# A change to a kernel

A Trainium2 kernel in raw Bass. Each change is traced through the code before it is run; then its result is given, and at the end why.

## The inputs

From the reference program:

~~~python
D_MODEL = 2048
BATCH = 1
SEQ = 256
DEPTH = 2
CHUNK = 64
NORM_EPS = 1e-6
MLSTM_HEADS = 4
MLSTM_DQK = 128
MLSTM_DV = 256
GATE_SOFTCAP = 15.0
RET_HEADS = 4
RET_DK = 256
RET_DV = 256
ROPE_BASE = 10000.0
GDN_QK_HEADS = 16
GDN_V_HEADS = 32
GDN_DK = 128
GDN_DV = 128
CONV_WIDTH = 4
D_FF = -(-8 * D_MODEL // (3 * 256)) * 256
MLSTM_QK_W = MLSTM_HEADS * MLSTM_DQK
MLSTM_V_W = MLSTM_HEADS * MLSTM_DV
RET_QK_W = RET_HEADS * RET_DK
RET_V_W = RET_HEADS * RET_DV
L0_SPLITS = [MLSTM_QK_W, MLSTM_QK_W, MLSTM_V_W, MLSTM_V_W, 2 * MLSTM_HEADS,
             RET_QK_W, RET_QK_W, RET_V_W, RET_V_W]
L0_IN_W = sum(L0_SPLITS)
L0_MIX_W = MLSTM_V_W + RET_V_W
GDN_QK_W = GDN_QK_HEADS * GDN_DK
GDN_V_W = GDN_V_HEADS * GDN_DV
GDN_CONV_C = 2 * GDN_QK_W + GDN_V_W
L1_SPLITS = [GDN_CONV_C, GDN_V_W, GDN_V_HEADS, GDN_V_HEADS]
L1_IN_W = sum(L1_SPLITS)
kernel_name = 'hybrid_mlstm_retention_gdn_trunk'
_drawn_inputs = setup_inputs
def setup_inputs(seed: int = 0) -> dict:
    key = jax.random.key(seed)
    ks = jax.random.split(key, 32)
    f32 = jnp.float32
    def dense(k, fan_in, fan_out):
        return jax.random.normal(k, (fan_in, fan_out), f32) * (fan_in ** -0.5)
    def gain(k, n):
        return 1.0 + 0.02 * jax.random.normal(k, (n,), f32)
    x = jax.random.normal(ks[0], (BATCH, SEQ, D_MODEL), f32)
    positions = jnp.broadcast_to(jnp.arange(SEQ, dtype=jnp.int32)[None, :], (BATCH, SEQ))
    i_bias = 0.1 * jax.random.normal(ks[1], (MLSTM_HEADS,), f32)
    f_bias = jnp.linspace(3.0, 6.0, MLSTM_HEADS, dtype=f32) + 0.1 * jax.random.normal(ks[2], (MLSTM_HEADS,), f32)
    dt = jnp.exp(jax.random.uniform(ks[3], (GDN_V_HEADS,), f32, minval=math.log(1e-3), maxval=math.log(1e-1)))
    return {
        'x': x,
        'positions': positions,
        'l0_norm_mix': gain(ks[4], D_MODEL),
        'l0_w_in': dense(ks[5], D_MODEL, L0_IN_W),
        'l0_gate_bias': jnp.concatenate([i_bias, f_bias]),
        'l0_mlstm_norm': gain(ks[6], MLSTM_V_W),
        'l0_w_out': dense(ks[7], L0_MIX_W, D_MODEL),
        'l0_norm_ffn': gain(ks[8], D_MODEL),
        'l0_w_gate': dense(ks[9], D_MODEL, D_FF),
        'l0_w_up': dense(ks[10], D_MODEL, D_FF),
        'l0_w_down': dense(ks[11], D_FF, D_MODEL),
        'l1_norm_mix': gain(ks[12], D_MODEL),
        'l1_w_in': dense(ks[13], D_MODEL, L1_IN_W),
        'l1_conv_w': jax.random.normal(ks[14], (CONV_WIDTH, GDN_CONV_C), f32) * (CONV_WIDTH ** -0.5),
        'l1_a_log': jnp.log(jax.random.uniform(ks[15], (GDN_V_HEADS,), f32, minval=1.0, maxval=16.0)),
        'l1_dt_bias': dt + jnp.log(-jnp.expm1(-dt)),
        'l1_gdn_norm': gain(ks[16], GDN_DV),
        'l1_w_out': dense(ks[17], GDN_V_W, D_MODEL),
        'l1_norm_ffn': gain(ks[18], D_MODEL),
        'l1_w_gate': dense(ks[19], D_MODEL, D_FF),
        'l1_w_up': dense(ks[20], D_MODEL, D_FF),
        'l1_w_down': dense(ks[21], D_FF, D_MODEL),
        'final_norm': gain(ks[22], D_MODEL),
    }
def setup_inputs(seed=0):
    import zlib
    import numpy as np
    out = dict(_drawn_inputs(seed))
    spreads = {}
    factors = {'l0_mlstm_norm': 6.029,
     'l0_norm_ffn': 3.506,
     'l1_norm_mix': 3.893,
     'l1_gdn_norm': 6.219,
     'l1_norm_ffn': 14.561,
     'final_norm': 8.017}
    for name, (base, spread) in spreads.items():
        noise = np.random.default_rng([zlib.crc32(name.encode()), seed]).standard_normal(out[name].shape)
        drawn = base * np.exp(spread * noise) if base else spread * noise
        out[name] = __import__('jax').numpy.asarray(drawn.astype(out[name].dtype))
    for name, factor in factors.items():
        out[name] = (out[name] * factor).astype(out[name].dtype)
    return out
~~~

## The kernel

This version passes the check below. Parts that the changes do not touch are left out, as marked.

~~~python
from contextlib import ExitStack
import numpy as np
import concourse.bass as bass
from concourse import mybir
F32 = mybir.dt.float32
F32R = mybir.dt.float32r
I32 = mybir.dt.int32
ALU = mybir.AluOpType
ACT = mybir.ActivationFunctionType
AX = mybir.AxisListType
P = 128
SEQ, D = 256, 2048
M = SEQ // P
KT = D // P
FF = -(-8 * D // (3 * 256)) * 256
FKT = FF // P
NB = 512
# ... lines 18 to 22 left out
CW = 4
ROUNDS = 4
LEAF = 32
# ... lines 26 to 46 left out
def shape_constants():
# ... lines 48 to 59 left out
    i, half = np.arange(LEAF)[None, :, None], np.arange(LEAF // 2)[None, None, :]
    parity = (np.arange(P) % LEAF // (LEAF // 2))[:, None, None]
    put("leaf_eye", (i == 2 * half + parity).reshape(P, -1))
# ... lines 63 to 71 left out
PHASES = [("l0a", KT // 2, 4), ("l0b", KT // 2, 2), ("l0c", KT // 2, 8), ("out0", KT // 2, 4), ("gu0", KT // 2, 2 * FF // NB),
          ("dn0", FKT // 2, 4), ("l1", KT // 2, 24), ("out1", KT, 4),
          ("gu1", KT // 2, 2 * FF // NB), ("dn1", FKT // 2, 4)]
UNIT0, BLOCK0, UPB = {}, {}, {}
_u = _b = 0
for _name, _upb, _nb in PHASES:
    UNIT0[_name], BLOCK0[_name], UPB[_name] = _u, _b, _upb
# ... lines 79 to 117 left out
def build(nc, A, out):
    with ExitStack() as ctx:
        def sb(name, shape, dt=F32):
            return ctx.enter_context(nc.sbuf_tensor(name, shape, dt))
        def sem(name):
            return ctx.enter_context(nc.semaphore(name))
# ... lines 124 to 126 left out
        x = sb("x", [P, M, D])
        xs = sb("xs", [P, M, NB])
# ... lines 129 to 136 left out
        rstd = sb("rstd", [P, M])
        epsc = sb("epsc", [P, 2])
        gate_t = sb("gate_t", [P, 10, 64])
# ... lines 140 to 175 left out
        prod = xs
# ... lines 177 to 200 left out
        St = xs[:, :, :].rearrange("p m (h n) -> p (m h) n", n=P)
# ... lines 202 to 210 left out
        fgain = nc.alloc_sbuf_tensor_at("fgain", [P, D], F32, offset=hT_at)
# ... lines 212 to 220 left out
        acc_read = [sem(f"acc_read{i}") for i in range(2)]
        consts_in = sem("consts_in")
# ... lines 223 to 225 left out
        xs_copied = sem("xs_copied")
# ... lines 227 to 257 left out
        root_set = sem("root_set")
        a_set = sem("a_set")
        et_set = sem("et_set")
        diag_set = sem("diag_set")
        leaf_set = sem("leaf_set")
        tt_zero = sem("tt_zero")
        tt_in = sem("tt_in")
        t_in = sem("t_in")
        k_tail_set = sem("k_tail_set")
        lev_psum = sem("lev_psum")
        lev_copy = sem("lev_copy")
        lev_sub = sem("lev_sub")
        end_psum = sem("end_psum")
        end_act = sem("end_act")
        end_dve = sem("end_dve")
        o_sq = sem("o_sq")
        o_mean = sem("o_mean")
        o_root = sem("o_root")
        o_normed = sem("o_normed")
        o_stored = sem("o_stored")
        o_loaded = [sem(f"o_loaded{r}") for r in range(ROUNDS - 1)]
        gated = sem("gated")
# ... lines 280 to 287 stand in the diff
        NORM_OF = {"out0": 1, "dn0": 2, "out1": 3, "dn1": 4}
        def l0_slots(mixer, w):
            if w in L0_SLOTS:
                next(mixer)
        def rounds(gdn, u):
            for r in range(ROUNDS):
                if 0 <= u - ROUND_AT[r] < ROUND_SLOTS:
                    gdn(r, u - ROUND_AT[r])
        tokens = lambda c: slice(c * P, (c + 1) * P)
        head = lambda h: slice(h * P, (h + 1) * P)
        flat = lambda t: t.rearrange("p a b -> p (a b)")
        quarter = lambda b: slice(b * LEAF, (b + 1) * LEAF)
        small = lambda slot, a, n: gate_t[:, slot, a:a + n]
        of_round = lambda slot, r, c: gate_t[:, slot, 32 * c + HV * r:32 * c + HV * r + HV]
        conv_tile = lambda r, b: (QKH + HQ * r, 2 * QKH + HV * r, HQ * r, 2 * QKH + HV * r + 4)[b]
        conv_out = (qkT[:, 4:8], vT, qkT[:, 0:4], vT)
        block = ctx.enter_context(nc.Block())
        @block.sync
        def _(sp):
            def unit(w, u, j, col):
                sp.wait_ge(lo_done, u - (SLOTS - 1))
                sp.dma_start(wraw[:, j % SLOTS, :].rearrange("p (k n) -> p k n", k=2),
                             col_block(w, col)[:, 2 * j:2 * j + 2, :]).then_inc(raw_in[j % SLOTS], 16)
            def first_unit(w, col, j):
                sp.dma_start(wraw[:, j, :].rearrange("p (k n) -> p k n", k=2),
                             col_block(w, col)[:, 2 * j:2 * j + 2, :]).then_inc(raw_in[j], 16)
            def phase(name, n_body, lo, hi, cols, tiles=range(64)):
                upb = UPB[name]
                with sp.Fori(lo, hi) as i:
                    for b, (wt, col) in enumerate(cols(i)):
                        for j in range(upb):
                            u = UNIT0[name] + (i * n_body + b) * upb + j
                            sp.wait_ge(lo_done, u - (SLOTS - 1))
                            s = (b * upb + j) % SLOTS
                            sp.dma_start(wraw[:, s, :].rearrange("p (k n) -> p k n", k=2),
                                         col_block(wt, col)[:, tiles[2 * j]:tiles[2 * j] + 2, :]).then_inc(raw_in[s], 16)
            def gate_columns(w, col, layer):
                sp.dma_start(gw_raw[layer][:].rearrange("p (k n) -> p k n", k=KT),
                             w.rearrange("(k p) n -> p k n", p=P)[:, :, col:col + GW[layer]]).then_inc(gw_in, 16)
            sp.dma_start(const[:, 0:P], A["shape_constants"][:, 0:P]).then_inc(first_in, 16)
            sp.dma_start(gains[:], A["gains"].rearrange("p (n k) -> p n k", n=4)).then_inc(first_in, 16)
            def first_x(n):
                sp.dma_start(x[:, :, n * NB:(n + 1) * NB], A["x"].rearrange("a (m p) n -> p (a m) n", p=P)[:, :, n * NB:(n + 1) * NB]
# ... lines 331 to 342 left out
            sp.dma_start(const[:, P:], A["shape_constants"][:, P:]).then_inc(consts_in, 16)
            sp.dma_start(gate_t[:, 9, 0:2].bitcast(I32), A["positions"]
                         ).then_inc(consts_in, 16)
            sp.dma_start(gate_t[:, 8, 0:8], A["l0_gate_bias"].rearrange("(a n) -> a n", a=1).to_broadcast([P, 8])
                         ).then_inc(consts_in, 16)
            sp.dma_start(mnorm[:], A["l0_mlstm_norm"].rearrange("(a n) -> a n", a=1).to_broadcast([P, MH * MDV])
                         ).then_inc(consts_in, 16)
# ... lines 350 to 358 left out
            phase("out0", 2, 0, 2, lambda i: [(A["l0_w_out"], i * 2 * NB + b * NB) for b in range(2)])
            phase("gu0", 2, 0, FF // NB, lambda i: [(A["l0_w_gate"], i * NB), (A["l0_w_up"], i * NB)])
            phase("dn0", 2, 0, 2, lambda i: [(A["l0_w_down"], i * 2 * NB + b * NB) for b in range(2)])
            l1_cols = [c for r in range(ROUNDS) for c in (2048 + 512 * r, 4096 + 1024 * r, 512 * r, 4096 + 1024 * r + NB)]
            l1_cols += [8192 + NB * n for n in range(2 * ROUNDS)]
            for b, col in enumerate(l1_cols):
                if b == 1:
                    sp.wait_ge(unit_used, UNIT0["l1"])
                    gate_columns(w1, L1_GATES, 1)
                    sp.dma_start(gnorm[:], A["l1_gdn_norm"].rearrange("(n a) -> n a", a=1)).then_inc(l1_const, 16)
                    sp.dma_start(conv_w[:], A["conv"].rearrange("p (c w) -> p c w", w=CW)).then_inc(l1_const, 16)
                    for n, g in enumerate(("l1_a_log", "l1_dt_bias")):
                        sp.dma_start(gate_t[:, 8, 32 * n:32 * n + 32], A[g].rearrange("(a n) -> a n", a=1).to_broadcast([P, 32])
                                     ).then_inc(l1_const, 16)
                for j in range(UPB["l1"]):
                    unit(w1, UNIT0["l1"] + b * UPB["l1"] + j, j, col)
            phase("out1", 2, 0, 2, lambda i: [(A["l1_w_out"], i * 2 * NB + b * NB) for b in range(2)], OUT1_W)
            phase("gu1", 2, 0, FF // NB, lambda i: [(A["l1_w_gate"], i * NB), (A["l1_w_up"], i * NB)])
            down1 = lambda i: [(A["l1_w_down"], i * 2 * NB + b * NB) for b in range(2)]
            phase("dn1", 2, 0, 1, down1)
            sp.wait_ge(unit_used, UNIT0["dn1"])
# ... lines 380 to 389 stand in the diff
                with pool.Fori(0, 2) as i:
                    for b in range(2):
                        pool.wait_ge(acc_read[b], i + (BLOCK0[name] // 2 + 1))
                        nc.gpsimd.tensor_copy(x[:, :, bass.ds(i * 2 * NB + b * NB, NB)], xs[:]).then_inc(xs_copied, 1)
            def decay_rows(r):
                for c in range(M):
                    nc.gpsimd.tensor_tensor(lam[:, c], C["after"].unsqueeze(1).to_broadcast([P, HV, P]),
                                            of_round(1, r, c).unsqueeze(2).to_broadcast([P, HV, P]), ALU.mult
                                            ).then_inc(lam_set, 1)
            def gdn(r):
                pool.wait_ge(a_set, D_AT(r, 1))
                nc.gpsimd.memset(TT[:], 0.0).then_inc(tt_zero, 1)
                pool.wait_ge(eat_psum, D_AT(r, 1))
                nc.gpsimd.memset(T[:], 0.0)
                pool.wait_ge(leaf_set, LEAF_AT(r, "T"))
                for b in range(3):
                    pool.drain()
                    a = nc.gpsimd.tensor_copy(T[quarter(b), :, :, quarter(b)].rearrange("p c h j -> p (c h) j"), leaf_T[quarter(b), :, :])
                a.then_inc(t_in, 1)
                pool.wait_ge(lev_psum, LEVEL_PSUM(r, "q64_0"))
                pool.wait_ge(tok_copy, TOK_AT(r, K))
                nc.gpsimd.tensor_tensor(k_tail[:].rearrange("p (k e) n -> p k e n", e=2),
                                        k_tok[:, 0, :].rearrange("p (k n) -> p k n", n=P).unsqueeze(2).to_broadcast([P, HQ, 2, P]),
                                        of_round(5, r, 0).rearrange("p (k e) -> p k e", e=2).unsqueeze(3).to_broadcast([P, HQ, 2, P]),
                                        ALU.mult).then_inc(k_tail_set, 1)
                if r < ROUNDS - 1:
                    pool.wait_ge(lev_psum, LEVEL_PSUM(r, "TT64_1"))
                    decay_rows(r + 1)
                    pool.wait_ge(o_normed, r + 1)
                    pool.dma_start(o_dram[:, r * HV * GD:(r + 1) * HV * GD].rearrange("(m p) n -> p m n", p=P), o_r[:]
                                   ).then_inc(o_stored, 16)
            keep_x("out0")
            keep_x("dn0")
            pool.wait_ge(gate_step, GATE_AT["log1p"])
            decay_rows(0)
# ... lines 425 to 431 stand in the diff
                wh = whi[:, slot, kk * NB:(kk + 1) * NB]
                for m in range(M):
                    tok = slice(m * P, (m + 1) * P)
                    nc.tensor.matmul(pair[m], hi[:, k, tok], wh, start=first, stop=False)
                    nc.tensor.matmul(pair[m], lo[:, k, tok], wh, start=False, stop=False)
            def lo_products(pair, k, k_last, hi, slot, kk):
                wl = wlo[:, slot, kk * NB:(kk + 1) * NB]
                for m in range(M):
                    mm = nc.tensor.matmul(pair[m], hi[:, k, m * P:(m + 1) * P], wl, start=False, stop=k_last)
                return mm
            def gemm_block(name, base_u, base_b, hi, lo, slot0, parity, midway=None, fresh=False, between=None, tiles=range(64)):
                upb = UPB[name]
                if not fresh:
                    pe.wait_ge(acc_read[parity], base_b)
                for j in range(upb):
                    pair = [acc[parity][:, m, :] for m in range(M)]
                    slot = (slot0 + j) % SLOTS
                    pe.wait_ge(hi_done, base_u + (j + 1))
                    for kk in range(2):
                        hi_products(pair, tiles[2 * j] + kk, hi, lo, slot, kk, j == 0 and kk == 0)
                    pe.wait_ge(lo_done, base_u + (j + 1))
                    for kk in range(2):
# ... lines 454 to 481 left out
            def body(name, i, n_body, hi, lo, midways, fresh=(), between=None, tiles=range(64)):
                for b in range(n_body):
                    upb = UPB[name]
                    gemm_block(name, i * (n_body * upb) + (UNIT0[name] + b * upb),
                               i * (n_body // 2) + (BLOCK0[name] + b) // 2, hi, lo, b * upb, b % 2,
                               midways[b], b in fresh, between, tiles)
            xs_tile = lambda m, t: xs[:, m, t * P:(t + 1) * P]
            prod_tile = lambda m, t: prod[:, m, t * P:(t + 1) * P]
            def residual_phase(name, hi, lo, transposed, tiles=range(64), last_f=None, between=None):
                done = 4 * (NORM_OF[name] - 1)
                def xt(i, b):
                    def f():
                        pe.wait_ge(acc_read[1 - b], i + (BLOCK0[name] // 2 + b))
# ... lines 495 to 502 left out
            def last_x_block(name):
                def between(w):
                    if w == 1:
                        pe.wait_ge(acc_read[1], BLOCK0[name] // 2 + 2)
                        transposes(xs_tile, aux[0], 4).then_inc(xt_ready, 1)
                    if w == 5:
                        pe.wait_ge(xlo_done, 4 * (NORM_OF[name] + 1))
                return between
            def ffn(name, after, n0):
                def tr(i):
                    def f():
                        pe.wait_ge(acc_read[1], i + BLOCK0[name] // 2)
                        if n0 or not isinstance(i, int) or i > 1:
# ... lines 516 to 518 left out
                body(name, 0, 2, hT_hi, hT_lo, [None, None], between=last_x_block(after))
# ... lines 520 to 525 left out
            def projected(blocks):
                for b in range(2):
                    pe.wait_ge(acc_read[b], blocks // 2)
            def l0_mixer():
                pe.wait_ge(consts_in, 16 * 4)
# ... lines 531 to 593 left out
            def gdn_gates():
                pe.wait_ge(gate_step, GATE_AT["log1p"])
                la = gate_t[:, 1, :]
                nc.tensor.matmul(aux4[2][:, 0:64], C["upto"], la, start=True, stop=True)
                nc.tensor.matmul(aux4[3][:, 0:64], C["after"], la, start=True, stop=True).then_inc(gate_step, 1)
            def gdn(r, s):
                def conv_transposes(b, to):
                    pe.wait_ge(acc_read[b % 2], (BLOCK0["l1"] + 4 * r + b) // 2 + 1)
# ... lines 602 to 769 left out
            last_x = last_x_block("dn0")
# ... lines 771 to 798 left out
            residual_phase("dn1", fT_hi, fT_lo, False, last_f=last_f[0], between=last_f[1])
        @block.scalar
        def _(act):
            def body(name, i, n_body, hook):
                upb = UPB[name]
                for b in range(n_body):
                    for j in range(upb):
# ... lines 806 to 808 left out
                        if not (isinstance(i, int) and i * n_body * upb + UNIT0[name] + w < SLOTS):
                            act.wait_ge(unit_used, i * (n_body * upb) + (UNIT0[name] + w - SLOTS + 1))
                        nc.scalar.activation(whi[:, s, :], wraw[:, s, :], ACT.Copy).then_inc(hi_done, 1)
                        hook(i, b, j)
            def gate_hi(layer):
                act.wait_ge(gw_in, 16 * (layer + 1))
                nc.scalar.activation(gw_hi[layer][:], gw_raw[layer][:], ACT.Copy).then_inc(gw_hi_done, 1)
            def gates_copy(layer):
                act.wait_ge(gw_used, layer + 1)
                w = GW[layer]
                nc.scalar.activation(gates_T[layer][0:w, :], aux4[2][0:w, 0:SEQ], ACT.Copy).then_inc(gates_out, 1)
            def copy_out(name, n, parity, dst, func=ACT.Copy):
                act.wait_ge(unit_used, n * UPB[name] + (UNIT0[name] + UPB[name]))
                for m in range(M):
                    a = nc.scalar.activation(dst(m), acc[parity][:, m, :], func, scale=rstd[:, m:m + 1])
                return a.then_inc(acc_read[parity], 1)
            def root(norm):
                act.wait_ge(mean_done, norm + 1)
                nc.scalar.activation(rms[:], mean[:], ACT.Sqrt, bias=epsc[:, 0:1], scale=1.0 / D).then_inc(rms_done, 1)
                act.wait_ge(rstd_done, norm + 1)
            def squares_of(n, src):
                for m in range(M):
                    a = nc.scalar.activation(aux[1][:, m * NB:(m + 1) * NB], src(m), ACT.Square,
                                             accum_out=ssq[:, m, bass.ds(n, 1)])
                return a
            def x_hi(norm, n, xt):
                act.wait_ge(xt_ready, n + (4 * norm + 1))
                for t in range(4):
                    a = nc.scalar.activation(hT_hi[:, bass.ds(n * 4 + t, 1), :].rearrange("p a b -> p (a b)"),
                                             xt[:, t * SEQ:(t + 1) * SEQ], ACT.Copy,
                                             scale=gains[:, norm, bass.ds(n * 4 + t, 1)])
                return a
            def x_block(norm, n, src):
                a = squares_of(n, src)
                if norm < 4:
                    a = x_hi(norm, n, aux[0])
                a.then_inc(xhi_done, 1)
            def residual_phase(name, first_block=lambda j: None):
                norm = NORM_OF[name]
                def hook(i, b, j):
                    if isinstance(i, int) and i == 0 and b == 0:
                        first_block(j)
                    if j == 7 and not (b == 0 and isinstance(i, int) and i == 0):
                        n = i * 2 + (b - 1)
                        act.drain()
                        act.wait_ge(acc_read[1 - b], i + (BLOCK0[name] // 2 + b))
                        x_block(norm, n, lambda m: xs[:, m, :])
# ... lines 856 to 858 left out
            def last_x_block(name):
                act.drain()
                act.wait_ge(acc_read[1], BLOCK0[name] // 2 + 2)
                x_block(NORM_OF[name], 3, lambda m: xs[:, m, :])
            def ffn(name, after, n0):
                def f_hi(i):
                    act.wait_ge(ft_ready, i + n0)
                    nc.scalar.activation(fT_hi[:, bass.ds(i * 4 - 4, 4), :].rearrange("p a b -> p (a b)"), aux[1][:, :], ACT.Copy
                                         ).then_inc(fhi_done, 1)
                def hook(i, b, j):
                    first = isinstance(i, int) and i == 0
                    if first and b == 0 and j == 3:
                        last_x_block(after)
                    if first and b == 0 and j == 4:
                        root(NORM_OF[after])
                    if b == 1 and j == 3:
                        if not (first and n0 == 0):
                            act.wait_ge(acc_read[1], i + BLOCK0[name] // 2)
# ... lines 877 to 890 left out
            def head_squares(base, h, to):
                for m in range(M):
                    nc.scalar.activation(aux4[1][:, m * 256:(m + 1) * 256], pr[:, m, base + h * 256:base + (h + 1) * 256],
                                         ACT.Square, accum_out=gate_t[:, 9, to + h * 2 + m:to + h * 2 + m + 1])
            def head_rms(at):
                act.drain()
                return nc.scalar.activation(gate_t[:, 9, 8:16], gate_t[:, 9, at:at + 8], ACT.Sqrt, bias=epsc[:, 0:1], scale=1.0 / 256)
            def l0_mixer():
                l0("pos")
                done(nc.scalar.activation(cs[:].rearrange("p a b c -> p (a b c)"), ang[:].rearrange("p a b c -> p (a b c)"), ACT.Sin))
                for i in range(2 * M):
# ... lines 902 to 905 left out
                    done(nc.scalar.activation(dst[:, :, m * P:(m + 1) * P], aux[i % 2][:, :].rearrange("p (a b) -> p a b", b=P), ACT.Copy))
                yield
                g8 = gate_t[:, 0, 0:16]
                l0("gates")
                done(nc.scalar.activation(g8, g8, ACT.Tanh, scale=1.0 / SOFTCAP))
                l0("cap")
                done(nc.scalar.activation(gate_t[:, 2, 0:8], gate_t[:, 2, 0:8], ACT.Exp, scale=-1.0))
                yield
                l0("m_tr")
                nc.scalar.activation(qmT[:, :, :].rearrange("p a b -> p (a b)"), aux[0][:, :], ACT.Copy)
                done(nc.scalar.activation(kmT[:, :, :].rearrange("p a b -> p (a b)"), aux[1][:, :], ACT.Copy))
                for h in range(RH):
# ... lines 918 to 920 left out
                    done(nc.scalar.activation(pr[:, :, VR + h * RD:VR + (h + 1) * RD], aux4[2].rearrange("p (m n) -> p m n", m=M), ACT.Copy))
                    act.drain()
                    head_squares(VR, h, 24)
                for h in range(MH):
# ... lines 925 to 929 left out
                    nc.scalar.activation(p_sb[:, 0:P], d_sb[:, 0:P], ACT.Exp, bias=gate_t[:, 5, 0:1])
                    nc.scalar.activation(p_sb[:, P:3 * P], d_sb[:, P:3 * P], ACT.Exp, bias=gate_t[:, 5, 1:2])
                    done(nc.scalar.activation(gate_t[:, 5, 2:4], gate_t[:, 5, 0:2], ACT.Exp))
# ... lines 933 to 935 left out
                    done(nc.scalar.activation(st_sb[:], aux4[0][:, 0:3 * P], ACT.Copy))
# ... lines 937 to 942 left out
                for g in range(4):
# ... lines 944 to 949 left out
                    done(nc.scalar.activation(mixT_hi[:, 4 * g:4 * g + 4, :].rearrange("p a b -> p (a b)"), aux[g % 2][:, :], ACT.Copy))
            def pr_out(name, i, b):
                first = {"l0a": QR, "l0b": QM, "l0c": VR}[name]
                copy_out(name, i * 2 + (b - 1), (b + 1) % 2, lambda m: pr[:, m, bass.ds(i * 2 * NB + (first + (b - 1) * NB), NB)],
                         ACT.Silu if name == "l0c" and b > 6 else ACT.Copy)
            def hook_a(i, b, j):
                first = isinstance(i, int) and i == 0
# ... lines 957 to 994 left out
            def gdn_gates():
                act.wait_ge(l1_const, 16 * 4)
                act.wait_ge(gate_step, GATE_AT["raw"])
                nc.scalar.activation(gate_t[:, 2, :], gate_t[:, 2, :], ACT.Exp, scale=-1.0)
                nc.scalar.activation(gate_t[:, 8, 0:32], gate_t[:, 8, 0:32], ACT.Exp)
                nc.scalar.activation(gate_t[:, 0, :], gate_t[:, 0, :], ACT.Sigmoid).then_inc(gate_step, 1)
                yield
                act.wait_ge(gate_step, GATE_AT["sums"])
                nc.scalar.activation(gate_t[:, 4, :], aux4[2][:, 0:64], ACT.Exp)
                nc.scalar.activation(gate_t[:, 5, :], aux4[3][:, 0:64], ACT.Exp).then_inc(gate_step, 1)
            def gdn(r, s):
                def tap(b):
                    act.wait_ge(conv_tr, TOK_AT(r, b))
                    for t in range(4):
                        w = conv_tile(r, b) + t
                        a = nc.scalar.activation(conv_out[b][:, t, :], aux[0][:, t * SEQ:(t + 1) * SEQ], ACT.Copy,
                                                 scale=conv_w[:, w, CW - 1:CW])
# ... lines 1012 to 1023 left out
                def turned(c):
                    act.wait_ge(eat_psum, D_AT(r, c))
                    nc.scalar.activation(ET[:, c].rearrange("p h n -> p (h n)"), aux[1][:, :], ACT.Copy).then_inc(et_copy, 1)
                def value_rows(b):
                    act.wait_ge(tok_tr, TOK_AT(r, b))
                    for c in range(M):
                        for h in range(4):
                            n = HV * c + 4 * (b == V1) + h
                            a = nc.scalar.activation(v_tok[int(b == V1)][:, c, h, :], aux[0][:, c * NB + h * P:c * NB + (h + 1) * P], ACT.Copy,
                                                     scale=small(3, n, 1))
                    a.then_inc(tok_copy, 1)
                def level_copy(step, dst, rows, cols):
                    for c in range(M):
                        act.wait_ge(lev_psum, LEVEL_PSUM(r, f"{step}_{c}"))
                        nc.scalar.activation(dst[0:rows, c].rearrange("p h n -> p (h n)"), aux[1][0:rows, c * NB:c * NB + cols], ACT.Copy
# ... lines 1039 to 1046 left out
                if s == 4:
                    turned(0)
                    act.wait_ge(tok_tr, TOK_AT(r, K))
                    nc.scalar.activation(flat(k_tok[:]), aux[0][:, :], ACT.Copy)
                    act.drain()
                    squares(K, 0)
                if s == 5:
                    nc.scalar.activation(small(2, 8, 8), small(2, 0, 8), ACT.Sqrt, bias=epsc[:, 0:1], scale=1.0).then_inc(root_set, 1)
# ... lines 1055 to 1057 left out
                if s == 9:
# ... lines 1059 to 1061 left out
                    for b in range(4):
                        a = nc.scalar.activation(diag[quarter(b), :, :],
                                                 A_[quarter(b), :, :, quarter(b)].rearrange("p c h j -> p (c h) j"), ACT.Copy)
# ... lines 1065 to 1074 left out
                if s == 21:
                    act.wait_ge(leaf_set, LEAF_AT(r, "TT"))
                    act.wait_ge(tt_zero, r + 1)
                    for b in range(4):
                        a = nc.scalar.activation(TT[quarter(b), :, :, quarter(b)].rearrange("p c h j -> p (c h) j"),
                                                 leaf_TT[quarter(b), :, :], ACT.Copy)
# ... lines 1081 to 1084 left out
                if s == 24:
                    act.wait_ge(tok_tr, TOK_AT(r, Q))
                    squares(Q, 24)
                    nc.scalar.activation(small(2, 32, 8), small(2, 24, 8), ACT.Sqrt, bias=epsc[:, 1:2], scale=float(GD)).then_inc(root_set, 1)
# ... lines 1089 to 1101 left out
                if s == 32:
                    act.wait_ge(end_psum, END_PSUM(r, "vn0"))
                    nc.scalar.activation(o_r[:, 0, :], aux[0][:, :], ACT.Copy).then_inc(end_act, 1)
                if s == 33:
                    if not r:
                        act.wait_ge(xs_copied, 8)
                    act.wait_ge(end_psum, END_PSUM(r, "s"))
                    nc.scalar.activation(flat(St), aux[0][:, :], ACT.Copy).then_inc(end_act, 1)
                if s == 34:
                    act.wait_ge(end_psum, END_PSUM(r, "qs"))
                    for h in range(HV):
                        a = nc.scalar.activation(qs[:, h, :], aux[1][:, head(h)], ACT.Copy, scale=of_round(4, r, 1)[:, h:h + 1])
                    a.then_inc(end_act, 1)
                if s == 35:
                    act.wait_ge(end_psum, END_PSUM(r, "vn1"))
                    nc.scalar.activation(o_r[:, 1, :], aux[0][:, :], ACT.Copy).then_inc(end_act, 1)
# ... lines 1118 to 1125 left out
                if s == 40:
                    act.wait_ge(o_mean, r + 1)
                    nc.scalar.activation(small(6, 16, 16), small(6, 16, 16), ACT.Sqrt, bias=epsc[:, 0:1], scale=1.0 / GD).then_inc(o_root, 1)
# ... lines 1129 to 1141 left out
            def o_split(n):
                act.wait_ge(o_tr, 2 * n + 2)
                for g in range(2):
                    t = O_AT[O_ORDER[n]] * HV + 4 * g
                    nc.scalar.activation(oT_hi[:, t:t + 4, :].rearrange("p a b -> p (a b)"), aux[g][:, :], ACT.Copy, scale=gnorm[:, 0:1]
                                         ).then_inc(o_hi, 1)
            def hook_l1(i, b, j):
                w = b * UPB["l1"] + j
                if w == 3:
                    last_x_block("dn0")
                if w == 4:
                    root(2)
                if w == GATES_AT:
                    gate_hi(1)
                if w == GATES_AT + 4:
                    gates_copy(1)
                if w in (GATES_AT + 7, GATES_AT + 12):
                    next(gates, None)
                if j == 3 and 1 <= b <= Z_BLOCK:
                    qkv_out(b - 1)
                if j == (5 if b == Z_BLOCK + 4 else 3) and b > Z_BLOCK:
                    z_out(b - Z_BLOCK - 1)
                rounds(gdn, w - AHEAD)
                if w - AHEAD in O_SLOTS:
                    o_split(O_SLOTS.index(w - AHEAD))
            body("l1", 0, 24, hook_l1)
            def last_round(j):
                if j == 3:
                    z_out(7)
                if j == 7:
                    o_split(3)
# ... lines 1173 to 1180 stand in the diff
            def body(name, i, n_body, hook):
                upb = UPB[name]
                for b in range(n_body):
                    for j in range(upb):
                        w = b * upb + j
                        s = w % SLOTS
                        dve.wait_ge(hi_done, i * (n_body * upb) + (UNIT0[name] + w + 1))
                        if not (isinstance(i, int) and i * n_body * upb + UNIT0[name] + w < SLOTS):
                            dve.wait_ge(unit_used, i * (n_body * upb) + (UNIT0[name] + w - SLOTS + 1))
                        V.tensor_tensor(wlo[:, s, :], wraw[:, s, :], whi[:, s, :].bitcast(F32), ALU.subtract).then_inc(lo_done, 1)
                        hook(i, b, j)
            def gate_lo(layer):
                dve.wait_ge(gw_hi_done, layer + 1)
                V.tensor_tensor(gw_lo[layer][:], gw_raw[layer][:], gw_hi[layer][:].bitcast(F32), ALU.subtract
                                ).then_inc(gw_lo_done, 1)
            def recip(norm):
                dve.wait_ge(rms_done, norm + 1)
                V.reciprocal(rstd[:], rms[:]).then_inc(rstd_done, 1)
                dve.drain()
            def x_lo(norm, n):
                dve.wait_ge(xhi_done, n + (4 * norm + 1))
                xt = aux[0] if norm else first_xt[n]
                if norm < 4:
                    for t in range(4):
                        a = V.scalar_tensor_tensor(
                            hT_lo[:, bass.ds(n * 4 + t, 1), :].rearrange("p a b -> p (a b)"),
                            xt[:, t * SEQ:(t + 1) * SEQ], gains[:, norm, bass.ds(n * 4 + t, 1)],
                            hT_hi[:, bass.ds(n * 4 + t, 1), :].rearrange("p a b -> p (a b)").bitcast(F32),
                            op0=ALU.mult, op1=ALU.subtract)
                    a.then_inc(xlo_done, 1)
            def mean_square():
                V.tensor_reduce(mean[:], ssq[:], AX.X, ALU.add).then_inc(mean_done, 1)
            def residual_phase(name, first_block=lambda j: None):
                norm = NORM_OF[name]
                def add(n, parity):
                    dve.wait_ge(unit_used, n * UPB[name] + (UNIT0[name] + UPB[name]))
                    if not (norm == 1 and isinstance(n, int) and n == 0):
                        dve.wait_ge(xs_copied, n + 4 * (norm - 1))
# ... lines 1219 to 1224 stand in the diff
                        return
                    if j == 3:
# ... lines 1227 to 1232 stand in the diff
                def last_x_block(j):
                    if j == 1:
                        add(3, 1)
                    if j == 3:
                        x_lo(norm, 3)
                        mean_square()
                    if j == 4:
                        recip(norm)
                return last_x_block
            def ffn(name, after, last_x_block, n0):
                norm = NORM_OF[after]
                def up(i):
                    dve.wait_ge(acc_read[0], i + BLOCK0[name] // 2)
                    dve.wait_ge(unit_used, i * (2 * UPB[name]) + UNIT0[name])
                    if isinstance(i, int) and i == 1:
                        dve.wait_ge(xs_copied, 4 * norm)
                    else:
                        dve.wait_ge(ft_ready, i + (n0 - 1))
                    for m in range(M):
                        a = V.scalar_tensor_tensor(prod[:, m, :], acc[1][:, m, :], rstd[:, m:m + 1], sg[:, m, :],
                                                   op0=ALU.mult, op1=ALU.mult)
                    a.then_inc(acc_read[1], 1)
                def f_lo(i):
                    dve.wait_ge(fhi_done, i + n0)
                    V.tensor_tensor(fT_lo[:, bass.ds(i * 4 - 4, 4), :].rearrange("p a b -> p (a b)"), aux[1][:, :],
                                    fT_hi[:, bass.ds(i * 4 - 4, 4), :].rearrange("p a b -> p (a b)").bitcast(F32), ALU.subtract
                                    ).then_inc(flo_done, 1)
                def hook(i, b, j):
                    first = isinstance(i, int) and i == 0
                    if first and b == 0:
                        last_x_block(j)
# ... lines 1264 to 1278 left out
            def log1p(dst, y, w):
                z, z2, p = (gate_t[:, k, 0:w] for k in (5, 6, 7))
# ... lines 1281 to 1297 left out
            V.memset(epsc[:, 0:1], EPS)
            V.memset(epsc[:, 1:2], GD * EPS).then_inc(eps_set, 1)
# ... lines 1300 to 1303 left out
            col = lambda k, a, b: gate_t[:, k, a:b]
# ... lines 1305 to 1308 left out
            def projected(blocks):
                for b in range(2):
                    dve.wait_ge(acc_read[b], blocks // 2)
# ... lines 1312 to 1329 left out
                V.tensor_scalar(d_rows[:, 0, :], C["after"], lf[0], None, ALU.mult)
                V.tensor_scalar(d_rows[:, 1, :], C["ones"], lf[1], None, ALU.mult)
                V.tensor_scalar(d_rows[:, 2, :], C["after"], lf[1], None, ALU.mult)
# ... lines 1333 to 1336 left out
            def rotate(i):
# ... lines 1338 to 1340 left out
                cos, sin = (cs[:, k, m, :].unsqueeze(1).to_broadcast([P, RH, P]) for k in (0, 1))
                for half, (f1, f2, op) in enumerate(((cos, sin, ALU.subtract), (sin, cos, ALU.add))):
# ... lines 1343 to 1345 left out
                    a = V.tensor_tensor(rot[:, :, half, :], rot_a[:], rot_b[:], op)
                    if half == 0:
                        dve.drain()
                done(a)
            def l0_mixer():
                dve.wait_ge(consts_in, 16 * 4)
                V.tensor_copy(col(9, 2, 4), gate_t[:, 9, 0:2].bitcast(I32))
# ... lines 1353 to 1365 left out
                for part in TWO_PI:
                    V.scalar_tensor_tensor(sin_a, turns, -part, sin_a, op0=ALU.mult, op1=ALU.add)
# ... lines 1368 to 1388 left out
                for m in range(M):
                    a = V.scalar_tensor_tensor(col(0, 8 * m, 8 * m + 8), aux4[2 + m][:, 0:8], rstd[:, m:m + 1], col(8, 0, 8),
# ... lines 1391 to 1443 left out
                for g in range(4):
                    if g == 2:
                        yield
                        l0("r_sq")
                        dve.wait_ge(acc_read[0], BLOCK0["out0"] // 2)
                        head_norm(VR, GR, None, range(0, 2))
                    if g == 3:
                        yield
                        l0("mix2_lo")
                        dve.wait_ge(acc_read[1], BLOCK0["out0"] // 2)
# ... lines 1454 to 1475 left out
            last_x_block = residual_phase("out0", last_heads)
            last_f = ffn("gu0", "out0", last_x_block, 0)
            last_x_block = residual_phase("dn0", last_f)
            def gdn_gates():
                dve.wait_ge(l1_const, 16 * 4)
                dve.wait_ge(gates_tr, 2)
                for m in range(M):
                    mm = slice(32 * m, 32 * m + 32)
                    V.tensor_scalar(gate_t[:, 0, mm], aux4[2 + m][:, 0:32], rstd[:, m:m + 1], None, ALU.mult)
                    V.scalar_tensor_tensor(gate_t[:, 1, mm], aux4[2 + m][:, 32:64], rstd[:, m:m + 1], gate_t[:, 8, 32:64],
                                           op0=ALU.mult, op1=ALU.add)
                dve.drain()
                a_pre = gate_t[:, 1, :]
                V.scalar_tensor_tensor(gate_t[:, 2, :], a_pre, -1.0, a_pre, op0=ALU.mult, op1=ALU.max).then_inc(gate_step, 1)
                yield
                dve.wait_ge(gate_step, GATE_AT["exp"])
                log1p(gate_t[:, 3, :], gate_t[:, 2, :], 64)
                V.scalar_tensor_tensor(gate_t[:, 3, :], a_pre, 0.0, gate_t[:, 3, :], op0=ALU.max, op1=ALU.add)
                dve.drain()
                for m in range(M):
                    mm = slice(32 * m, 32 * m + 32)
                    a = V.scalar_tensor_tensor(gate_t[:, 1, mm], gate_t[:, 3, mm], -1.0, gate_t[:, 8, 0:32], op0=ALU.mult, op1=ALU.mult)
# ... lines 1498 to 1500 left out
                V.scalar_tensor_tensor(gate_t[:, 7, :], gate_t[:, 0, :], -1.0, gate_t[:, 4, :], op0=ALU.mult, op1=ALU.mult
                                       ).then_inc(gate_step, 1)
                dve.drain()
            def gdn(r, s):
                by_kv = lambda slot, a: small(slot, a, M * HV).rearrange("p (c k e) -> p c k e", c=M, e=2)
                by_k = lambda slot, a: small(slot, a, M * HQ).rearrange("p (c k) -> p c k", c=M).unsqueeze(3).to_broadcast([P, M, HQ, 2])
                per_round = lambda slot: gate_t[:, slot, :].rearrange("p (c h) -> p c h", c=M)[:, :, HV * r:HV * r + HV
# ... lines 1508 to 1520 left out
                def masked(step, src, half, to):
                    dve.wait_ge(gram, GRAM_AT(r, step))
                    V.tensor_tensor(to[:].rearrange("p c k n -> p (c k) n"), src[:, :].rearrange("p (k n) -> p k n", n=P),
                                    C["low_up"][:, half * P:(half + 1) * P].unsqueeze(1).to_broadcast([P, M * HQ, P]), ALU.mult
# ... lines 1525 to 1531 left out
                def leaf_start():
                    dve.wait_ge(diag_set, r + 1)
                    V.transpose(lead[:].rearrange("p j i -> p (j i)"),
                                diag[:].rearrange("p k j -> p j k").unsqueeze(2).to_broadcast([P, LEAF, 2, LEAF // 2]))
                    V.tensor_copy(leaf_t[:].rearrange("p i c -> p (i c)"), C["leaf_eye"])
                    dve.drain()
                def leaf(first, last):
                    for j in range(first, last):
# ... lines 1540 to 1542 left out
                        V.tensor_tensor(p, lead[:, j, j + 1:].unsqueeze(2).to_broadcast([P, rows, cols]),
                                        leaf_t[:, j:j + 1, 0:cols].to_broadcast([P, rows, cols]), ALU.mult)
# ... lines 1545 to 1591 left out
                if s == 26:
                    dve.wait_ge(gram_mask, GRAM_AT(r, "kq"))
                    for c in range(M):
                        dve.wait_ge(et_copy, D_AT(r, c))
                        e = ET[:, c].rearrange("p (k e) n -> p k e n", e=2)
                        a = V.tensor_tensor(e, e, kqm[:, c].unsqueeze(2).to_broadcast([P, HQ, 2, P]), ALU.mult)
# ... lines 1598 to 1627 left out
                if s == 41:
# ... lines 1629 to 1634 left out
                    V.tensor_tensor(o, o, small(6, 48, 16).unsqueeze(2).to_broadcast([P, M * HV, GD]), ALU.mult).then_inc(o_normed, 1)
            def gate(n):
# ... lines 1637 to 1640 left out
                dve.wait_ge(acc_read[n % 2], (BLOCK0["l1"] + Z_BLOCK) // 2 + n // 2 + 1)
# ... lines 1642 to 1647 left out
                    V.scalar_tensor_tensor(flat2(oT_lo[:, t:t + 4, :]), aux[g][:, :], gnorm[:, 0:1],
                                           flat2(oT_hi[:, t:t + 4, :]).bitcast(F32), op0=ALU.mult, op1=ALU.subtract).then_inc(o_lo, 1)
            gates = gdn_gates()
            def hook_l1(i, b, j):
                w = b * UPB["l1"] + j
                if b == 0:
                    last_x_block(j)
                if w == GATES_AT:
                    gate_lo(1)
                if w in (GATES_AT + 6, GATES_AT + 8, GATES_AT + 13):
                    next(gates, None)
                if w in Z_GATED:
                    gate(Z_GATED.index(w))
                rounds(gdn, w - AHEAD)
                if w - AHEAD in O_SLOTS:
                    o_split(O_SLOTS.index(w - AHEAD))
            body("l1", 0, 24, hook_l1)
            def last_round(j):
                if j == 5:
                    gate(7)
                if j == 9:
                    o_split(3)
# ... lines 1670 to 1682 stand in the diff
def layout(inputs):
    arrays = {f"in_{name}": np.ascontiguousarray(inputs[name]) for name in WEIGHTS}
    gains = [np.asarray(inputs[n]).reshape(KT, P).T for n in ("l0_norm_mix", "l0_norm_ffn", "l1_norm_mix", "l1_norm_ffn")]
    arrays["in_gains"] = np.ascontiguousarray(np.concatenate(gains, 1))
    conv = np.asarray(inputs["l1_conv_w"]).reshape(CW, -1, P)
    arrays["in_conv"] = np.ascontiguousarray(conv.transpose(2, 1, 0).reshape(P, -1))
    arrays["in_positions"] = np.ascontiguousarray(np.asarray(inputs["positions"]).reshape(M, P).T)
    arrays["in_shape_constants"] = shape_constants()
    return arrays
def kernel(**inputs):
    import concourse.bacc as bacc
    from concourse.bass_utils import run_bass_kernel_spmd
    nc = bacc.Bacc("TRN2", target_bir_lowering=False, num_devices=1)
    arrays = layout(inputs)
    aps = {name[3:]: nc.dram_tensor(name, a.shape, mybir.dt.from_np(a.dtype), kind="ExternalInput").ap()
           for name, a in arrays.items()}
    out = nc.dram_tensor("out_y", (SEQ, D), F32, kind="ExternalOutput").ap()
    build(nc, aps, out)
    r = run_bass_kernel_spmd(nc, [arrays], core_ids=[0])
    return r.results[0]["out_y"].reshape(1, SEQ, D)
~~~

## The check

Each version is built for the chip and then run in the instruction-level simulator with its race detector on. The run must end, and the outputs must be finite and agree with the reference within bounds. A version can fail by a data race, a semaphore race, a deadlock, NaN or inf, wrong values, a read of memory that it has not written, or a refusal by the build. The simulator fills memory that was never written with NaN and refuses most reads of bytes that still belong to an earlier tile.

## Change 1, to the kernel above

~~~diff
--- before.py
+++ after.py
@@ -280,8 +280,9 @@
         o_tr = sem("o_tr")
         o_hi = sem("o_hi")
         o_lo = sem("o_lo")
-        epi_step = sem("epi_step")
+        epi_step = [sem(f"epi_step{m}") for m in range(M)]
         l1_const = sem("l1_const")
+        x_gained = sem("x_gained")
         out_done = sem("out_done")
         def col_block(w, col):
             return w.rearrange("(k p) n -> p k n", p=P)[:, :, bass.ds(col, NB)]
@@ -380,10 +381,12 @@
             sp.dma_start(fgain[:], A["final_norm"].rearrange("(a n) -> a n", a=1).to_broadcast([P, D])
                          ).then_inc(consts_in, 16)
             phase("dn1", 2, 1, 2, down1)
-            for m in range(M):
-                sp.wait_ge(epi_step, m + 1)
-                sp.dma_start(out[m * P:(m + 1) * P, :], x[:, m, :]).then_inc(out_done, 16)
-            sp.wait_ge(out_done, 16 * M)
+            half = lambda n: slice(n * D // 2, (n + 1) * D // 2)
+            for n in range(2):
+                for m in range(M):
+                    sp.wait_ge(epi_step[m], n + 1)
+                    sp.dma_start(out[m * P:(m + 1) * P, half(n)], x[:, m, half(n)]).then_inc(out_done, 16)
+            sp.wait_ge(out_done, 16 * 2 * M)
         @block.gpsimd
         def _(pool):
             def keep_x(name):
@@ -425,7 +428,9 @@
             for r in range(ROUNDS):
                 gdn(r)
             keep_x("out1")
-            keep_x("dn1")
+            for n in range(3):
+                pool.wait_ge(acc_read[n % 2], BLOCK0["dn1"] // 2 + n // 2 + 1)
+                nc.gpsimd.tensor_copy(x[:, :, n * NB:(n + 1) * NB], xs[:]).then_inc(xs_copied, 1)
         @block.tensor
         def _(pe):
             def hi_products(pair, k, hi, lo, slot, kk, first):
@@ -1173,8 +1178,13 @@
             residual_phase("out1", last_round)
             last_f = ffn("gu1", "out1", FF // NB)
             residual_phase("dn1", last_f)
+            nc.scalar.activation(gate_t[:, 9, 0:1], epsc[:, 0:1], ACT.Sqrt)
             last_x_block("dn1")
             root(4)
+            act.wait_ge(x_gained, 4)
+            for n in range(2):
+                nc.scalar.activation(x[:, 1, n * D // 2:(n + 1) * D // 2], x[:, 1, n * D // 2:(n + 1) * D // 2], ACT.Copy, scale=rstd[:, 1:2]
+                                     ).then_inc(epi_step[1], 1)
         @block.vector
         def _(dve):
             V = nc.vector
@@ -1219,6 +1229,12 @@
                     dve.wait_ge(xhi_done, n + 4 * norm)
                     V.tensor_tensor(xs[:], acc[parity][:, :, :], x[:, :, bass.ds(n * NB, NB)], ALU.add
                                     ).then_inc(acc_read[parity], 1)
+                def x_gain(n):
+                    dve.wait_ge(consts_in, 16 * 5)
+                    dve.wait_ge(xs_copied, n + 13)
+                    part = x[:, :, bass.ds(n * NB, NB)]
+                    V.tensor_tensor(part, part, fgain[:, bass.ds(n * NB, NB)].unsqueeze(1).to_broadcast([P, M, NB]), ALU.mult
+                                    ).then_inc(x_gained, 1)
                 def hook(i, b, j):
                     if b == 0 and isinstance(i, int) and i == 0:
                         first_block(j)
@@ -1227,6 +1243,11 @@
                         add(i * 2 + (b - 1), (b + 1) % 2)
                     if j == 7:
                         x_lo(norm, i * 2 + (b - 1))
+                    if norm == 4 and not isinstance(i, int):
+                        if j == 9:
+                            x_gain(i * 2 + (b - 2))
+                        if b == 1 and j == 12:
+                            x_gain(i * 2)
                 body(name, 0, 2, hook)
                 with dve.Fori(1, 2) as i:
                     body(name, i, 2, hook)
@@ -1670,13 +1691,14 @@
             last_x_block = residual_phase("out1", last_round)
             last_f = ffn("gu1", "out1", last_x_block, FF // NB)
             last_x_block = residual_phase("dn1", last_f)
-            for j in (1, 3, 4):
-                last_x_block(j)
-            dve.wait_ge(xs_copied, 16)
-            dve.wait_ge(consts_in, 16 * 5)
-            for m in range(M):
-                V.scalar_tensor_tensor(x[:, m, :], x[:, m, :], rstd[:, m:m + 1], fgain[:], op0=ALU.mult, op1=ALU.mult
-                                       ).then_inc(epi_step, 1)
+            last_x_block(1)
+            dve.drain()
+            V.tensor_tensor(x[:, :, 3 * NB:], xs[:], fgain[:, 3 * NB:].unsqueeze(1).to_broadcast([P, M, NB]), ALU.mult).then_inc(x_gained, 1)
+            last_x_block(3)
+            last_x_block(4)
+            for n in range(2):
+                V.tensor_scalar(x[:, 0, n * D // 2:(n + 1) * D // 2], x[:, 0, n * D // 2:(n + 1) * D // 2], rstd[:, 0:1], None, ALU.mult
+                                ).then_inc(epi_step[0], 1)
 WEIGHTS = ["x", "l0_w_in", "l0_gate_bias", "l0_mlstm_norm", "l0_w_out", "l0_w_gate", "l0_w_up", "l0_w_down",
            "l1_w_in", "l1_a_log", "l1_dt_bias", "l1_gdn_norm", "l1_w_out", "l1_w_gate", "l1_w_up", "l1_w_down",
            "final_norm"]
~~~

### Trace

1. The hunks, in order.
 - Semaphores: `epi_step` becomes a list of M = 2, and `x_gained` is new.
 - SP tail: four half-row output DMAs of `x[:, m, half(n)]`, each waiting on `epi_step[m]`, with a final wait of 64 on `out_done`.
 - Pool: `keep_x("dn1")` (four copies xs to x) becomes three copies with static slices.
 - ACT tail: a Sqrt into `gate_t[:, 9, 0:1]`, then, after `root(4)`, a wait on `x_gained` and two in-place scalings of `x[:, 1]`.
 - DVE residual_phase: new `x_gain(n)`, which multiplies x block n by `fgain` in place.
 - DVE hook: calls it for norm 4 at j == 9 and j == 12.
 - DVE tail: block 3 is computed from xs and fgain, then two `tensor_scalar` run on `x[:, 0]`. The waits on `xs_copied` 16 and `consts_in` 80 go away.

2. Constants. FF = 22*256 = 5632, FKT = 44, so UPB["dn1"] = 22 and j runs 0..21; slots 9 and 12 exist. Blocks before dn1: 4+2+8+4+22+4+24+4+22 = 94, so BLOCK0//2 = 47.

3. Pool counts. n=0 waits `acc_read[0]` >= 48, n=1 waits `acc_read[1]` >= 48, n=2 waits `acc_read[0]` >= 49. The old loop waited `i + (BLOCK0[name] // 2 + 1)`, giving 48, 48, 49, 49, so the first three match. The copies take `xs_copied` from 12 to 13, 14, 15. No fourth increment comes. Does any wait still need 16? `add(n)` waits `n + 4 * (norm - 1)`: 12, 13, 14, 15 for n = 0..3. `ffn` waits `4 * norm`, which is 12 for gu1. The wait on 16 was in the removed tail. No printed wait is stranded.

4. Which x_gain calls run? `body(name, 0, 2, hook)` has an int i and skips them. In `dve.Fori(1, 2)` with i valued 1:
 - b=0 j=9: n = 2+0-2 = 0, wait xs_copied 13.
 - b=1 j=9: n = 1, wait 14.
 - b=1 j=12: n = 2, wait 15.
 The call depends on the Fori value not being a Python int. The kernel uses that value in `bass.ds` and guards it with `isinstance(i, int)` as though it were symbolic, but the type for a one-trip loop is not printed. That is a small residual doubt; if it were an int, `x_gained` would stop at 1 and ACT would hang. The expression `i*2 + (b-2)` has the same form as `i * 2 + (b - 1)` already used as an offset.

5. Can those waits hang DVE? add(0) runs at i=0 b=1 j=3, add(1) at i=1 b=0 j=3, and add(2) at i=1 b=1 j=3. Each precedes its x_gain on the same queue. Pool needs only acc_read, which these adds increment, and has finished its earlier work. The waits are satisfiable.

6. Is fgain there when DVE waits `consts_in` 80 at i=1 b=0 j=9? SP issues the fgain DMA after `phase("dn1", 2, 0, 1, down1)` and `unit_used` >= UNIT0["dn1"], before the second dn1 phase. DVE reaches i=1 only through units whose weights SP loads after that DMA was issued, and the DMA waits for nothing from DVE's second trip. There is no cycle. Four earlier increments of 16 plus this one make exactly 80, so the value means all five landed.

7. fgain lies at `hT_at`. The read moves earlier into dn1; does anything write that place then? In ACT, `x_block` calls `x_hi` only if norm < 4, and DVE's `x_lo` writes only if norm < 4; dn1 has norm 4. The matmul reads of hT in gu1 end before the DMA by the `unit_used` wait. dn1 itself reads `fT_hi, fT_lo`. Contents hold.

8. x block n in place: who else touches it? add(n) reads it and increments acc_read on completion; Pool then writes it; `xs_copied` n+13 orders x_gain after Pool. ACT's squares read xs, and the PE tiles printed read xs. Blocks of other n are disjoint. The residual value of block n is not used again after add(n), so the gain does not leak into ssq or into another sum.

9. Block 3. `last_x_block(1)` is add(3, 1): it waits xs_copied 15, so Pool has finished reading xs block 2, and xhi_done 3+16 = 19, so ACT has finished its squares. It writes xs. The Trainium skill warns that the implicit DRAIN does not cover a same-engine read after write; here `dve.drain()` stands between. The product then reads xs and `fgain[:, 3 * NB:]` (512 columns, broadcast over M) into x columns 1536..2047. fgain was already awaited earlier in this engine's stream. ACT reads xs at the same time, which is two readers. Every block of x gets its gain exactly once: 0, 1, 2 in the loop and 3 here.

10. `last_x_block(3)`: x_lo(4, 3) waits xhi_done 20, then mean_square. `last_x_block(4)`: recip waits rms_done 5, writes rstd, drains. ACT side: acc_read[1] >= 49 from add(3), squares, xhi_done 20, root(4) waits mean_done 5, increments rms_done, waits rstd_done 5. The two chains alternate without a cycle.

11. ACT scaling. `x_gained` gets three increments in the loop and one for block 3, total 4, all from DVE in order. ACT waits for 4 and for rstd_done, then scales `x[:, 1]` halves 0..1023 and 1024..2047. Pool's writes are ordered through DVE's waits. DVE's final ops touch only `x[:, 0]`; they follow recip's drain, which covers both rstd and the x_gain writes. The halves are disjoint between engines and between instructions.

12. The early Sqrt. Input epsc is EPS = 1e-6, so the result is 1e-3, finite. The target `gate_t[:, 9, 0:1]` held positions, read by DVE in the layer 0 mixer; many DVE semaphores have been awaited by ACT since, and none of the printed dn1 or tail code reads the slot. An omitted bias also occurs in `ACT.Exp, scale=-1.0`, so the call form is legal. ACT is strict FIFO per the Trainium skill (TensorE's page on queue depth), and no later printed instruction uses the value.

13. Operand rules. `tensor_tensor` and `tensor_scalar` run on SBUF fp32, all starting at partition 0, so no quadrant mismatch. ACT Copy with a [P,1] scale is the form used in `copy_out`. Two more semaphores are taken against the 256 on the core, of which some are reserved; the full list is partly left out, but the printed names are under that.

14. Output. DMA order is (0,0), (0,1), (1,0), (1,1), waiting epi_step[m] >= n+1. Each list entry has one incrementing engine with two increments: DVE for 0, ACT for 1. `n * D // 2` gives 0, 1024, 2048. Four DMAs of 16 make 64, and only the full total is awaited. All rows and columns are covered. Splitting `epi_step` per m avoids mixing increments of two engines.

15. Values: (x·gain)·rstd replaces (x·rstd)·gain, a rounding difference only.

16. Weighing: no fault was found. The riskiest new access is x_gain(n) rewriting x right after Pool's copy, closed by `dve.wait_ge(xs_copied, n + 13)`; next is the ACT read of x, closed by `act.wait_ge(x_gained, 4)`. Remaining doubt is the type of the one-trip Fori value and the left-out lines. The forecast is a pass.

Verdict before the run: it passes the check (chance of passing: 88 in 100).

### Result

The version deadlocked.

~~~text
DeadlockException: Deadlock detected!
simulate(): machine quiescent with 7 timeline(s) still parked — deadlock:
  The program has branches, so an instruction said to be still to come may never run.
  Core 0: ACT is stuck at I-16663 (Activation, kernel.py:1186): x_gained (Sem178) is 1 and must be >= 4. Everything found on this core that adds to it has run; DVE I-20455 (TensorTensor, kernel.py:1696) is the last in program order.
  Core 0: PL is stuck at I-20477 (EventSemaphore, just after kernel.py:433): barrier_Pool_Activation_PE_DVE_SP_gather (Sem96) is 2 and must be >= 4. SP I-20474 (Drain, just after kernel.py:388) would add 1, but comes 4 instructions after I-1953, where SP is stuck; 1 more instruction would add to it.
  Core 0: DVE is stuck at I-20473 (EventSemaphore, just after kernel.py:1700): barrier_Pool_Activation_PE_DVE_SP_release (Sem97) is 0 and must be >= 1. PL I-20478 (EventSemaphore) would add 4, but comes 1 instruction after I-20477, where PL is stuck.
  Core 0: PE is stuck at I-20471 (EventSemaphore): barrier_Pool_Activation_PE_DVE_SP_release (Sem97) is 0 and must be >= 1. PL I-20478 (EventSemaphore) would add 4, but comes 1 instruction after I-20477, where PL is stuck.
  Core 0: SP is stuck at I-1953 (DMACopy, kernel.py:388): epi_step1 (Sem176) is 0 and must be >= 1. ACT I-16663 (Activation, kernel.py:1186) would add 1, but ACT is stuck at it; 1 more instruction would add to it.
~~~

## Trying a fix

Step 4 named this outcome: the trip value of `dve.Fori(1, 2)` is an int, so `not isinstance(i, int)` built no `x_gain`. Hence ACT sees `x_gained` 1, needing 4, and SP stays at `epi_step1`. The test must exclude only trip 0.

~~~diff
--- before.py
+++ after.py
@@ -1244,5 +1244,5 @@
                     if j == 7:
                         x_lo(norm, i * 2 + (b - 1))
-                    if norm == 4 and not isinstance(i, int):
+                    if norm == 4 and not (isinstance(i, int) and i == 0):
                         if j == 9:
                             x_gain(i * 2 + (b - 2))
~~~

The new test admits trip 1 whether its value is an int or symbolic, so blocks 0, 1 and 2 get their gain and `x_gained` reaches 4. The three calls wait for `xs_copied` 13, 14 and 15, each after its own `add`. The risk is that these calls were never built or run before: their `consts_in` 80 wait, the `fgain` reads and the in-place writes meet the race detector for the first time. Their order appears closed. Chance of passing: 92 in 100.

The patched version passed the check.

The run confirms the cause: four increments of `x_gained` arrive, the program ends, and the outputs agree with the reference; the patched version was not run on a chip. It cures the fault, because the three missing `x_gain` calls are now in the program. It adds no order beyond what the change planned and gives up no part of it. No other printed guard on `i` tests the type alone.

## Why change 1 failed

The rule is that instructions under a Python test exist only if the test holds while the kernel is built, and that a one-trip `Fori` with constant bounds yields a plain int. The message and the repair together show it: for a symbolic `i` the two guards agree. Before the change, the printed guards that test the type of `i` also tested its value. A chip would hang as well, since the increments are absent from the program (not run).

The trace in hindsight. Step 4 went wrong. It named the exact failure, then set it aside because the value was used "as though it were symbolic". Use in `bass.ds` proves nothing, since `body(name, 0, 2, hook)` sends an int down the same paths. The guards next to it, such as `isinstance(i, int) and i == 0`, test the value as well as the type, and so stay right for int 1.

Steps 5, 6, 7, 8, 11, 15 and 16 built on it: the three increments from the loop and the waits on `consts_in` 80 and on `xs_copied` n+13 were not in the program. Step 7 had the read of `fgain` move into dn1, where none was built. Step 15 had every block multiplied by the gain and then by `rstd`, but blocks 0 to 2 were never multiplied by the gain. Step 14 counted two ACT increments of `epi_step[1]` that never came. Step 9 was doubly false. Blocks 0 to 2 got no gain, and "fgain was already awaited" fails because the only printed DVE wait on `consts_in` 80 sits in the skipped `x_gain`. The tail's read of `fgain` then had no direct wait; no race there was reported. The patched version emits the wait.

To carry over. When a change emits instructions under a Python type test on a loop variable, check what a constant one-trip `Fori` yields, and recount the increments for both an int and a symbolic value. A guard that drops the value test its neighbours carry needs a reason of its own why both kinds of value build the right instructions.
